# A change to a kernel

A Trainium2 kernel in Tile. Each change is traced through the code before it is run; then its result is given, and at the end why.

## The inputs

From the reference program:

~~~python
D_MODEL = 1024
BATCH = 1
SEQ = 512
DEPTH = 1
HEAD_DIM = 64
A_HEADS = 8
B_HEADS = 8
IDX_HEADS = 8
IDX_DIM = 64
DILATED_PATTERNS = ((128, 1), (512, 4), (2048, 16))
TOPK_MAX = 256
D_A = A_HEADS * HEAD_DIM
D_B = B_HEADS * HEAD_DIM
D_FF = ((8 * D_MODEL + 767) // 768) * 256
ROPE_THETA = 10000.0
RMS_EPS = 1e-6
BLOCK = 128
ATTN_SCALE = HEAD_DIM ** -0.5
IDX_SCALE = (IDX_DIM ** -0.5) * (IDX_HEADS ** -0.5)
IN_SPLITS = (D_A, D_A, D_A, D_B, HEAD_DIM, HEAD_DIM, IDX_HEADS * IDX_DIM, IDX_DIM, IDX_HEADS, D_MODEL, D_MODEL)
IN_OFFSETS = tuple(int(o) for o in np.cumsum(IN_SPLITS)[:-1])
D_IN = int(sum(IN_SPLITS))
kernel_name = 'hybrid_dilated_dsa_gated_block'
_drawn_inputs = setup_inputs
def setup_inputs(seed: int = 0) -> dict:
    key = jax.random.key(seed)
    ks = jax.random.split(key, 12)
    f32 = jnp.float32
    def dense(k, shape, fan_in):
        return jax.random.normal(k, shape, f32) * fan_in ** -0.5
    def gain(k, shape):
        return 1.0 + 0.02 * jax.random.normal(k, shape, f32)
    return {
        'x': jax.random.normal(ks[0], (BATCH, SEQ, D_MODEL), f32),
        'norm_mix': gain(ks[1], (DEPTH, D_MODEL)),
        'w_in': dense(ks[2], (DEPTH, D_MODEL, D_IN), D_MODEL),
        'w_up_a': dense(ks[3], (DEPTH, D_A, D_MODEL), D_A),
        'w_up_b': dense(ks[4], (DEPTH, D_B, D_MODEL), D_B),
        'w_out': dense(ks[5], (DEPTH, D_MODEL, D_MODEL), D_MODEL),
        'norm_ffn': gain(ks[6], (DEPTH, D_MODEL)),
        'w_gate': dense(ks[7], (DEPTH, D_MODEL, D_FF), D_MODEL),
        'w_up': dense(ks[8], (DEPTH, D_MODEL, D_FF), D_MODEL),
        'w_down': dense(ks[9], (DEPTH, D_FF, D_MODEL), D_FF),
        'norm_final': gain(ks[10], (D_MODEL,)),
    }
def setup_inputs(seed=0):
    import zlib
    import numpy as np
    out = dict(_drawn_inputs(seed))
    spreads = {}
    factors = {'norm_mix': 4.492, 'norm_ffn': 3.75, 'norm_final': 2.921}
    for name, (base, spread) in spreads.items():
        noise = np.random.default_rng([zlib.crc32(name.encode()), seed]).standard_normal(out[name].shape)
        drawn = base * np.exp(spread * noise) if base else spread * noise
        out[name] = __import__('jax').numpy.asarray(drawn.astype(out[name].dtype))
    for name, factor in factors.items():
        out[name] = (out[name] * factor).astype(out[name].dtype)
    return out
~~~

## The kernel

This version passes the check below.

~~~python
import math
from contextlib import ExitStack, contextmanager
import numpy as np
import concourse.bass as bass
import concourse.tile as tile
from concourse import mybir
from concourse._compat import with_exitstack
from concourse.masks import make_identity
F32 = mybir.dt.float32
F32R = mybir.dt.float32r
AF = mybir.ActivationFunctionType
ALU = mybir.AluOpType
P = 128
T = 512
D = 1024
KT = D // P
NB = T // P
HD = 64
NH = 8
DFF = 2816
NF = DFF // P
D_IN = 4808
TOPK = 128
EPS = 1e-6
NEG = -1.0e30
LOWEST = -3.0e38
ATTN_SCALE = HD ** -0.5
IDX_SCALE = (64 ** -0.5) * (8 ** -0.5)
QA, KA, VA, QB, KB, VB, QI, KI, WI, GA, GB = (
    0, 512, 1024, 1536, 2048, 2112, 2176, 2688, 2752, 2760, 3784)
@with_exitstack
def hybrid_block(ctx: ExitStack, tc: tile.TileContext, x, norm_mix, w_in, w_up_a, w_up_b, w_out,
                 norm_ffn, w_gate, w_up, w_down, norm_final, c_rope, c_ropeT, c_mask, out):
    nc = tc.nc
    x2 = x.rearrange("b t d -> (b t) d")
    out2 = out.rearrange("b t d -> (b t) d")
    win, wua, wub, wo = w_in[0], w_up_a[0], w_up_b[0], w_out[0]
    wg, wu, wd = w_gate[0], w_up[0], w_down[0]
    const = ctx.enter_context(tc.tile_pool(name="const", bufs=1))
    kp = ctx.enter_context(tc.tile_pool(name="kp", bufs=1))
    small = ctx.enter_context(tc.tile_pool(name="small", bufs=4))
    at_stack = ExitStack()
    wp = ctx.enter_context(tc.tile_pool(name="wp", bufs=1))
    ap = at_stack.enter_context(tc.tile_pool(name="ap", bufs=1))
    levels = {}
    @contextmanager
    def level(n):
        saved = tc.cur_priority
        tc.cur_priority = levels.get(n, 1000000 * n)
        try:
            yield
        finally:
            levels[n] = tc.cur_priority
            tc.cur_priority = saved
    def k2(dt=F32, name="k2"):
        return kp.tile([P, 512], dt, tag="k2", bufs=K2, name=name)
    K2 = 39
    RAW, WB = 5, 8
    NFP = 12
    TKL = 4
    VAB = 3
    LOWB = 1
    PRE = 2
    DV = 0
    LEAD = 8
    GAT = (1, 2, 5)
    UPA = 4
    RES = 4
    NQB = 20
    SW1, SW2 = (0,), (1,)
    SQD = (0, 1)
    WPER = (1, 0, 1)
    NWARM = 12
    W2A = 4
    SPB2 = 2
    PH = (-1,)
    IA, IB, IC = 3, 3, 3
    W2B = 4
    GSX, GSQ = 1, nc.sync
    WB0 = 2
    GTF = 1
    NSB = 2
    SQ = {0: (), 1: (0, 1), 2: (2, 3)}
    GROUPS = ((0,), (1,), (2, 3))
    KLP = 1
    SPA = (3, 3, 2, 1)
    SPB = 3
    TK = (1, 1, 1)
    DVE_T = 99
    MARGIN = 3
    ET = mybir.EngineType
    MENG = {ET.PE, ET.DVE, ET.Activation, ET.Pool}
    RT1, RT2, RT3 = 1, 1, 1
    PLO = [(0, 1)]
    PLOA = (1,)
    YB = 4
    DOTF = 1.0
    ident = const.tile([P, P], F32, name="ident")
    make_identity(nc, ident)
    xs = []
    tc.cur_priority = 1000000
    def load_x(b):
        halves = []
        for h in range(2):
            t = k2(name=f"x_{b}_{h}")
            nc.sync.dma_start(t, x2[b * P:(b + 1) * P, h * 512:(h + 1) * 512])
            halves.append(t)
        return halves
    WMAX = 512
    cnt = [0]
    MAN = [False]
    class Chunk:
        def __init__(self, src, cols, kts=KT, per=2, pool_lo=None):
            self.cols, self.kts, self.per, self.pool_lo = cols, kts, per, pool_lo
            self.n = sum(c for _, c in cols)
            self.sv = src.rearrange("(k p) c -> p k c", p=P)
            self.res, self.pending, self.fetched = [], None, []
        def done(self):
            return len(self.res) == self.kts and self.pending is None
        def view(self, tile_):
            return tile_[:, :self.per * self.n].rearrange("p (a c) -> p a c", a=self.per)
        def fetch(self):
            k0 = len(self.res) + self.per * len(self.fetched)
            raw = self.view(wp.tile([P, WMAX], F32, tag="raw", bufs=RAW, name="raw"))
            o = 0
            for c0, cn in self.cols:
                nc.sync.dma_start(raw[:, :, o:o + cn], self.sv[:, k0:k0 + self.per, c0:c0 + cn])
                o += cn
            self.fetched.append(raw)
        def more(self):
            if self.pending:
                raw, hi, lo = self.pending
                cnt[0] += 1
                who = self.pool_lo or PLO[0]
                eng = nc.gpsimd if who[cnt[0] % len(who)] else nc.vector
                eng.tensor_tensor(lo, raw, hi.bitcast(F32), op=ALU.subtract)
                self.pending = None
                return
            if not self.fetched:
                self.fetch()
            raw = self.fetched.pop(0)
            hi = self.view(wp.tile([P, WMAX], F32R, tag="whi", bufs=WB, name="whi"))
            lo = self.view(wp.tile([P, WMAX], F32R, tag="wlo", bufs=WB, name="wlo"))
            nc.scalar.activation(hi, raw, AF.Copy)
            self.res += [(hi[:, j], lo[:, j]) for j in range(self.per)]
            self.pending = (raw, hi, lo)
        def __getitem__(self, k):
            while k >= len(self.res) or (self.pending and k >= len(self.res) - self.per):
                self.more()
            return self.res[k]
    def chunk(*args, **kw):
        c = Chunk(*args, **kw)
        while not c.done():
            c.more()
        return c
    coming = []
    def ahead():
        while coming and coming[0].done():
            coming.pop(0)
        if coming:
            coming[0].more()
    def stream(*args, **kw):
        c = Chunk(*args, **kw)
        return lambda: c
    def mm3(o, l, r, start, stop):
        nc.tensor.matmul(o, l[0], r[0], start=start, stop=False)
        nc.tensor.matmul(o, l[1], r[0], start=False, stop=False)
        nc.tensor.matmul(o, l[0], r[1], start=False, stop=stop)
    ps = ctx.enter_context(tc.tile_pool(name="ps", bufs=1, space=bass.MemoryType.PSUM))
    def acc(name="acc"):
        return ps.tile([P, 512], F32, tag="acc", bufs=3, name=name)
    def trp(name="tr"):
        return ps.tile([P, 512], F32, tag="tr", bufs=2, name=name)
    def sps(name="s"):
        return ps.tile([P, 512], F32, tag="s", bufs=3, name=name)
    gs = const.tile([16, P], F32, name="gs")
    start = ExitStack()
    start.enter_context(tc.manual_schedule())
    warm = const.tile([P, 1], F32, name="warm")
    nc.scalar.activation(warm, ident[:, 0:1], AF.Sqrt)
    if GSX:
        xs.append(load_x(0))
    GSQ.dma_start(gs[0:8, :], norm_mix.rearrange("o (k p) -> (o k) p", p=P))
    GSQ.dma_start(gs[8:16, :], norm_ffn.rearrange("o (k p) -> (o k) p", p=P))
    if not GSX:
        xs.append(load_x(0))
    W_I1 = Chunk(win, [(QI, 256)], pool_lo=SW1)
    W_I2 = Chunk(win, [(QI + 256, 328)], per=1, pool_lo=SW2)
    for i in range(4):
        W_I1.fetch()
    for b in range(1, NB):
        xs.append(load_x(b))
    W_I2.fetch()
    rope = k2(name="rope").rearrange("p (b s d) -> p b s d", b=NB, s=2)
    nc.sync.dma_start(rope, c_rope)
    ropeT = ap.tile([P, 2, 512], F32, name="ropeT")
    wt = acc("warm")
    for _ in range(NWARM):
        nc.tensor.transpose(wt[:, :P], ident, ident)
    gT = const.tile([P, 16], F32, name="gT")
    def turn_g():
        gp = acc("gp")
        nc.tensor.transpose(gp[:, :16], gs, ident[:16, :16])
        nc.vector.tensor_copy(gT, gp[:, :16])
    if GTF:
        turn_g()
    def rstd_of(v, n, name, r=None, scaled=False):
        q = [small.tile([P, n], F32, tag=f"rstd{i}", name=f"{name}_{i}") for i in range(3)]
        t = small.tile([P, n], F32, tag="rstd_t", name=f"{name}_t")
        nc.scalar.activation(q[0], v, AF.Sqrt)
        nc.vector.reciprocal(q[0], q[0])
        for i, three in ((0, 3.0), (1, 12.0)):
            if n == 1:
                nc.vector.scalar_tensor_tensor(t, q[i], v, q[i], op0=ALU.mult, op1=ALU.mult)
            else:
                nc.vector.tensor_tensor(t, q[i], q[i], op=ALU.mult)
                nc.vector.tensor_tensor(t, t, v, op=ALU.mult)
            nc.vector.scalar_tensor_tensor(q[i + 1], t, three, q[i], op0=ALU.subtract, op1=ALU.mult)
        if scaled:
            return q[2]
        r = const.tile([P, n], F32, name=f"{name}_r") if r is None else r
        nc.vector.tensor_scalar(r, q[2], 0.0625, None, op0=ALU.mult)
        return r
    def mean_sq(s0, s1, n, name):
        v = small.tile([P, n], F32, tag="rstd_v", name=f"{name}_v")
        nc.vector.tensor_scalar(v, s0, 1.0 / D, EPS, op0=ALU.mult, op1=ALU.add)
        nc.vector.scalar_tensor_tensor(v, s1, 1.0 / D, v, op0=ALU.mult, op1=ALU.add)
        return v
    def row_bcast(r, name, alloc, pool=None):
        p_ = alloc("rb")
        for b in range(NB):
            nc.tensor.transpose(p_[:, b * P:(b + 1) * P], r[:, b:b + 1].to_broadcast([P, P]), ident)
        t = pool.tile([P, 512], F32, name=name) if pool else k2(name=name)
        nc.vector.tensor_copy(t, p_)
        return t
    hT = [(k2(F32R, f"hTh{k}"), k2(F32R, f"hTl{k}")) for k in range(KT)]
    rs1 = const.tile([P, NB], F32, name="rs1")
    def turn_x(bs, kk):
        n = len(bs)
        p_ = [alloc("xT") for alloc in ((trp, sps) if kk else (sps, trp))]
        for j in range(4):
            for i, b in enumerate(bs):
                k = kk + j
                nc.tensor.transpose(p_[j % 2][:, (j // 2 * n + i) * P:(j // 2 * n + i + 1) * P],
                                    xs[b][k // 4][:, (k % 4) * P:(k % 4 + 1) * P], ident)
        return p_
    def split_x(p_, bs, kk):
        n = len(bs)
        c = slice(bs[0] * P, (bs[-1] + 1) * P)
        for j in range(4):
            k = kk + j
            hi, lo = hT[k]
            src = p_[j % 2][:, j // 2 * n * P:(j // 2 + 1) * n * P]
            nc.scalar.activation(hi[:, c], src, AF.Copy, scale=gT[:, k:k + 1])
            nc.vector.scalar_tensor_tensor(lo[:, c], src, gT[:, k:k + 1], hi[:, c].bitcast(F32), op0=ALU.mult, op1=ALU.subtract)
            yield
    ssh = const.tile([P, NB, 2], F32, name="ssh")
    def square_x(b):
        for h in range(2):
            jk = ap.tile([P, 512], F32, tag="sm", bufs=4, name="junk")
            if SQD[h]:
                nc.vector.scalar_tensor_tensor(jk, xs[b][h], 1.0, xs[b][h], op0=ALU.mult, op1=ALU.mult, accum_out=ssh[:, b, h:h + 1])
            else:
                nc.scalar.activation(jk, xs[b][h], AF.Square, accum_out=ssh[:, b, h:h + 1])
    queue, later = [], []
    debt = [0.0]
    def defer(n, fn):
        if MAN[0]:
            later.append([n, fn])
        else:
            fn()
    def settle(n=1):
        for _ in range(n):
            for e in later:
                e[0] -= 1
            while any(e[0] <= 0 for e in later):
                i = next(i for i, e in enumerate(later) if e[0] <= 0)
                later.pop(i)[1]()
    def run_part():
        cost, part = queue.pop(0)
        part()
        settle()
        if MAN[0]:
            ahead()
        topk_some(TK[2])
        debt[0] -= cost
    def fill(us):
        debt[0] += us
        with level(3):
            while queue and debt[0] > 0:
                run_part()
        if not queue:
            debt[0] = min(debt[0], 0.0)
    def drain(until=0):
        with level(3):
            while len(queue) > until:
                run_part()
            if not queue:
                settle(9)
        debt[0] = 0.0
    def proj_parts(get_w, n, b, done, alloc=None):
        p_ = []
        def part(k0):
            if k0 == 0:
                p_.append((alloc or acc)("proj"))
            W = get_w()
            for k in range(k0, k0 + 4):
                hi, lo = hT[k]
                mm3(p_[0][:, :n], (hi[:, b * P:(b + 1) * P], lo[:, b * P:(b + 1) * P]), W[k], k == 0, k == KT - 1)
            if k0 + 4 == KT:
                done(p_[0])
        return [(12 * n / 2400, lambda k0=k0: part(k0)) for k0 in (0, 4)]
    def lazily(make):
        got = []
        def get():
            if not got:
                got.append(make())
            return got[0]
        return get
    def rope_to(z, src, nh, b):
        r = rs1[:, b:b + 1]
        s3 = src.rearrange("p (h d) -> p h d", d=HD)
        if nh <= 4:
            t1 = k2(name="t1")
            t1, t2 = t1[:, :nh * HD], t1[:, 256:256 + nh * HD]
        else:
            t1, t2 = k2(name="t1")[:, :nh * HD], k2(name="t2")[:, :nh * HD]
        t13 = t1.rearrange("p (h d) -> p h d", d=HD)
        t23 = t2.rearrange("p (h d) -> p h d", d=HD)
        C = rope[:, b, 0, :].unsqueeze(1).to_broadcast([P, nh, HD])
        Sn = rope[:, b, 1, 0:32].unsqueeze(1).to_broadcast([P, nh, 32])
        Sp = rope[:, b, 1, 32:64].unsqueeze(1).to_broadcast([P, nh, 32])
        nc.vector.scalar_tensor_tensor(t13, s3, r, C, op0=ALU.mult, op1=ALU.mult)
        nc.vector.scalar_tensor_tensor(t23[:, :, 0:32], s3[:, :, 32:64], r, Sn, op0=ALU.mult, op1=ALU.mult)
        nc.vector.scalar_tensor_tensor(t23[:, :, 32:64], s3[:, :, 0:32], r, Sp, op0=ALU.mult, op1=ALU.mult)
        nc.gpsimd.tensor_tensor(z, t1, t2, op=ALU.add)
    HALF = [slice(0, 64), slice(64, 128)]
    HALF = [slice(0, 64), slice(64, 128)]
    def queries(z, name):
        q = [k2(F32R, f"{name}{h}") for h in range(2)]
        for h, r in enumerate(HALF):
            nc.scalar.activation(q[h][r, :], z[r, :], AF.Copy)
        def low():
            for h, r in enumerate(HALF):
                nc.vector.tensor_tensor(q[h][HALF[1 - h], :], z[r, :], q[h][r, :].bitcast(F32), op=ALU.subtract)
        defer(1, low)
        return q
    def key_pair(z, name):
        hi, lo = k2(F32R, name + "h"), k2(F32R, name + "l")
        nc.scalar.activation(hi, z, AF.Copy)
        nc.vector.tensor_tensor(lo, z, hi.bitcast(F32), op=ALU.subtract)
        return (hi, hi), (lo, lo)
    def keys(z, name):
        hi, lo = [[k2(F32R, f"{name}{h}{x}") for h in range(2)] for x in "hl"]
        for h, r in enumerate(HALF):
            nc.scalar.activation(hi[h][r, :], z[r, :], AF.Copy)
            nc.scalar.activation(hi[h][HALF[1 - h], :], z[r, :], AF.Copy)
        def low():
            for h, r in enumerate(HALF):
                (nc.gpsimd if KLP else nc.vector).tensor_tensor(lo[h][r, :], z[r, :], hi[h][r, :].bitcast(F32), op=ALU.subtract)
                nc.scalar.activation(lo[h][HALF[1 - h], :], lo[h][r, :].bitcast(F32), AF.Copy)
        defer(1, low)
        return hi, lo
    def key_twice(z, name):
        hi, lo = k2(F32R, name + "h"), k2(F32R, name + "l")
        r = HALF[0]
        for o in HALF:
            nc.scalar.activation(hi[o, :], z[r, :], AF.Copy)
        def low():
            for o in HALF:
                nc.vector.tensor_tensor(lo[o, :], z[r, :], hi[r, :].bitcast(F32), op=ALU.subtract)
        defer(1, low)
        return (hi, hi), (lo, lo)
    def heads_T(zs, slot, name):
        p_ = acc(name)
        for b in range(NB):
            nc.tensor.transpose(p_[:, b * P:(b + 1) * P], zs[b][:, slot * P:(slot + 1) * P], ident)
        return p_
    def slot_parts(get_w, m, done):
        p_ = []
        def part(k0):
            if k0 == 0:
                p_.append(acc("slot"))
            W = get_w()
            for k in range(k0, k0 + 2):
                mm3(p_[0], (W[k][0][:, m * P:(m + 1) * P], W[k][1][:, m * P:(m + 1) * P]), hT[k], k == 0, k == KT - 1)
            if k0 + 2 == KT:
                done(p_[0])
        return [(6 * 512 / 2400, lambda k0=k0: part(k0)) for k0 in range(0, KT, 2)]
    def rope_T(p_, rows, then):
        raw, sw, z = kp.tile([P, 512], F32, tag="rp", bufs=2, name="raw"), k2(name="sw"), k2(name="z")
        nc.scalar.activation(raw, p_, AF.Copy)
        for i in range(rows // 32):
            o = 32 * (i ^ 1)
            nc.sync.dma_start(sw[32 * i:32 * i + 32, :], raw[o:o + 32, :])
        r = slice(0, rows)
        def straight():
            (nc.vector if RT1 else nc.gpsimd).tensor_tensor(z[r, :], raw[r, :], ropeT[r, 0, :], op=ALU.mult)
        def crossed():
            (nc.vector if RT2 else nc.gpsimd).tensor_tensor(sw[r, :], sw[r, :], ropeT[r, 1, :], op=ALU.mult)
            (nc.vector if RT3 else nc.gpsimd).tensor_tensor(z[r, :], z[r, :], sw[r, :], op=ALU.add)
            defer(1, lambda: then(z))
        defer(1, straight)
        defer(3, crossed)
        return raw
    def idx_parts(res, tiles):
        zs = lazily(lambda: [k2(name=f"z1_{b}") for b in range(2)] + [k2(name=f"z2_{b}") for b in range(NB)])
        z1 = lambda b: zs()[b // 2][:, (b % 2) * 256:(b % 2 + 1) * 256]
        z2 = lambda b: zs()[2 + b][:, :384]
        def done1(p_, b):
            rope_to(z1(b), p_[:, :256], 4, b)
        def done2(p_, b):
            rope_to(z2(b)[:, :320], p_[:, :320], 5, b)
            nc.gpsimd.tensor_copy(z2(b)[:, 320:384], z2(b)[:, 256:320])
            nc.vector.tensor_scalar(tiles[:, b, :], p_[:, 320:328], rs1[:, b:b + 1], IDX_SCALE, op0=ALU.mult, op1=ALU.mult)
        first = [proj_parts(lambda: W_I1, 256, b, lambda p_, b=b: roped.append(lambda: done1(p_, b)), sps if b >= SPB2 else None) for b in range(NB)]
        second = [proj_parts(lambda: W_I2, 328, b, lambda p_, b=b: done2(p_, b)) for b in range(NB)]
        def turn(i, z, slot):
            return [(0.43, lambda: res.__setitem__(i, (queries if i else key_pair)(heads_T([z(b) for b in range(NB)], slot, f"idx{i}"), f"idx{i}")))]
        return (first, second, [turn(1, z1, 0), turn(2, z1, 1)], [turn(0, z2, 2), turn(3, z2, 0), turn(4, z2, 1)])
    def mqa_parts(res):
        ws = [stream(win, [(QB + 256 * c, 256)]) for c in range(2)] + [stream(win, [(KB, 128)], per=4)]
        def done_q(i, p_):
            rope_T(p_, P, lambda z: res.__setitem__(1 + i, queries(z, f"qB{i}")))
        def done_kv(p_):
            kv.append(rope_T(p_, HD, lambda z: res.__setitem__(0, key_twice(z, "kB"))))
        def turn_v():
            t_ = acc("vT")
            for b in range(NB):
                nc.tensor.transpose(t_[:, b * HD:(b + 1) * HD], kv[0][HALF[1], b * P:(b + 1) * P], ident[HALF[1], HALF[1]])
            v = vb()
            for b in range(NB):
                src = t_[:, b * HD:(b + 1) * HD]
                nc.scalar.activation(v[:, b, 0:64], src, AF.Copy, scale=rs1[:, b:b + 1])
                nc.vector.scalar_tensor_tensor(v[:, b, 64:128], src, rs1[:, b:b + 1],
                                               v[:, b, 0:64].bitcast(F32), op0=ALU.mult, op1=ALU.subtract)
        kv = []
        return ([slot_parts(ws[2], 0, done_kv)] +
                [slot_parts(ws[i // 2], i % 2, lambda p_, i=i: done_q(i, p_)) for i in range(4)], [(0.43, turn_v)], ws)
    va = {}
    def va_parts(c):
        get_w = stream(win, [(VA + 256 * c, 256)])
        def done(p_, b):
            for pr in (2 * c, 2 * c + 1):
                if b == 0:
                    va[pr] = ap.tile([P, NB, 2, P], F32R, tag="va", bufs=VAB, name=f"va{pr}")
                src = p_[:, pr % 2 * P:(pr % 2 + 1) * P].rearrange("p (s d) -> p s d", s=2)
                vh, vl = va[pr][:, b, :, 0:64], va[pr][:, b, :, 64:128]
                nc.scalar.activation(vh, src, AF.Copy, scale=rs1[:, b:b + 1])
                defer(1, lambda vl=vl, src=src, vh=vh: nc.vector.scalar_tensor_tensor(
                    vl, src, rs1[:, b:b + 1], vh.bitcast(F32), op0=ALU.mult, op1=ALU.subtract))
        return [proj_parts(get_w, 256, b, lambda p_, b=b: done(p_, b)) for b in range(NB)], get_w
    qkA = {}
    def qka_parts(pr):
        get_w = stream(win, [(QA + P * pr, P), (KA + P * pr, P)])
        qkA[pr] = {}
        def done(m, p_):
            rope_T(p_, P, lambda z: qkA[pr].__setitem__(m, (keys if m else queries)(z, f"qk{m}A{pr}")))
        return [slot_parts(get_w, m, lambda p_, m=m: done(m, p_)) for m in range(2)], get_w
    def gate_parts(base, c, store):
        get_w = stream(win, [(base + c * 256, 256)])
        def part(m, k0, p_):
            if k0 == 0:
                p_.append(acc("gate"))
            W = get_w()
            for k in range(k0, k0 + 2):
                l = (W[k][0][:, m * P:(m + 1) * P], W[k][1][:, m * P:(m + 1) * P])
                mm3(p_[0], l, hT[k], k == 0, k == KT - 1)
            if k0 + 2 == KT:
                t = k2(name="gate")
                nc.vector.tensor_tensor(t, p_[0], rb1[0], op=ALU.mult)
                defer(1, lambda: nc.scalar.activation(t, t, AF.Tanh, scale=0.5))
                store.append(t)
        res = []
        for m in range(2):
            p_ = []
            res.append([(6 * 512 / 2400, lambda m=m, k0=k0, p_=p_: part(m, k0, p_)) for k0 in range(0, KT, 2)])
        return res, get_w
    def flat(*lists):
        return [x for l in lists for x in l]
    def qk(o, q, k, half, b, w):
        qs = slice(b * P, (b + 1) * P)
        return [(o[:, :w], q[half][:, qs], part[half][:, :w]) for part in k]
    def qk_units(units, name):
        tiles = [sps(name) for _ in units]
        mms = [qk(t, q, k, half, b, (b + 1) * P) for t, (q, k, half, b) in zip(tiles, units)]
        for i in range(2):
            for m in mms:
                nc.tensor.matmul(*m[i], start=i == 0, stop=i == 1)
        return tiles
    zero = const.tile([P, P], F32, name="zero")
    nc.gpsimd.memset(zero, 0.0)
    maskb = {0: const.tile([P, P], F32, name="maskb0")}
    nc.gpsimd.affine_select(out=maskb[0], in_=zero, compare_op=ALU.is_ge, fill=NEG, base=0,
                            pattern=[[-1, P]], channel_multiplier=1)
    top, cur = {}, {}
    def topk_ops():
        for r in range(TOPK // 8):
            for b in (3, 2, 1):
                src = score[b] if r == 0 else cur[b]
                yield nc.vector.max(top[b][:, 8 * r:8 * r + 8], src[:, :(b + 1) * P])
            if r < TOPK // 8 - 1:
                for b in (3, 2, 1):
                    w = (b + 1) * P
                    src = score[b] if r == 0 else cur[b]
                    yield nc.vector.match_replace(cur[b][:, :w], top[b][:, 8 * r:8 * r + 8], src[:, :w], LOWEST)
        for b in (3, 2, 1):
            w = (b + 1) * P
            thr = top[b][:, TOPK - 1:TOPK]
            need = small.tile([P, 1], F32, name="need")
            e0 = ap.tile([P, TOPK], F32, tag="e0", bufs=1, name="e0")
            yield nc.vector.tensor_scalar(e0, top[b], thr, None, op0=ALU.is_equal, op1=ALU.add, accum_out=need)
            eq = ap.tile([P, 512], F32, tag="eq", bufs=1, name="eq")[:, :w]
            yield nc.vector.tensor_scalar(eq, score[b][:, :w], thr, None, op0=ALU.is_equal)
            cs = cur[b][:, :w]
            yield nc.vector.tensor_tensor_scan(cs, eq, eq, 0.0, op0=ALU.add, op1=ALU.bypass)
            yield nc.vector.scalar_tensor_tensor(eq, cs, need, eq, op0=ALU.is_le, op1=ALU.mult)
            yield nc.vector.scalar_tensor_tensor(eq, score[b][:, :w], thr, eq, op0=ALU.is_gt, op1=ALU.add)
            yield nc.vector.tensor_scalar(score[b][:, :w], eq, 1.0, -NEG, op0=ALU.subtract, op1=ALU.mult)
            maskb[b] = score[b]
    topk = []
    def topk_some(n):
        with level(TKL):
            for _ in range(n):
                if topk and next(topk[0], None) is None:
                    topk.clear()
    PTW = 3 * 384 + 512
    def pt_view(t, j0, n, c0, c):
        v = bass.AP(tensor=t.tensor, offset=t.offset + j0 * 384 + c0, ap=[t.ap[0], [384, n], [1, c]])
        return v
    class Head:
        def __init__(self, q, k, half, mask, v, store):
            self.q, self.k, self.half, self.mask, self.v, self.store = q, k, half, mask, v, store
            self.ph = self.pl = None
        def softmax(self, p_, b):
            w = (b + 1) * P
            sm = ap.tile([P, 512], F32, tag="sm", bufs=4, name="sm")[:, :w]
            st = small.tile([P, 3], F32, name="st", bufs=8)
            nc.vector.tensor_tensor_reduce(sm, p_[:, :w], self.mask(b), -ATTN_SCALE, 3.0e38, ALU.add, ALU.min, st[:, 0:1])
            nc.scalar.activation(sm, sm, AF.Exp, bias=st[:, 0:1], scale=-1.0, accum_out=st[:, 1:2])
            return sm, st
        def normalise(self, sm, st):
            nc.vector.reciprocal(st[:, 2:3], st[:, 1:2])
            nc.gpsimd.tensor_scalar(sm, sm, st[:, 2:3], 1.0, op0=ALU.mult, op1=ALU.mult)
        def turn(self, sm, b):
            if self.ph is None:
                self.ph = ap.tile([P, PTW], F32R, tag="pth", bufs=2, name="pth")
                self.pl = ap.tile([P, PTW], F32R, tag="ptl", bufs=2, name="ptl")
            t_ = trp("pT")
            for j in range(b + 1):
                nc.tensor.transpose(t_[:, j * P:(j + 1) * P], sm[:, j * P:(j + 1) * P], ident)
            oh = pt_view(self.ph, 0, b + 1, b * P, P)
            ol = pt_view(self.pl, 0, b + 1, b * P, P)
            t3 = t_[:, :(b + 1) * P].rearrange("p (j c) -> p j c", c=P)
            nc.scalar.activation(oh, t3, AF.Copy)
            return lambda: nc.vector.tensor_tensor(ol, t3, oh.bitcast(F32), op=ALU.subtract)
        def values(self):
            y = sps("y")
            for j in range(NB):
                ph, pl = (t[:, j * 512:j * 384 + 512] for t in (self.ph, self.pl))
                v = self.v(j)
                if j == NB - 1:
                    nc.tensor.matmul(y[0:64, j * P:], v[:, 0:64], pl, start=False, stop=False)
                nc.tensor.matmul(y[:, j * P:], v, ph, start=j == 0, stop=j == NB - 1)
                if j < NB - 1:
                    nc.tensor.matmul(y[0:64, j * P:], v[:, 0:64], pl, start=False, stop=False)
            low = ap.tile([64, 512], F32, tag="low", bufs=LOWB, name="low")
            nc.scalar.activation(low, y[64:128, :], AF.Copy)
            to = self.store()
            return lambda: nc.vector.tensor_tensor(to, y[0:64, :], low, op=ALU.add)
    heads = {}
    turning, ready = [], []
    def attn_step(t, make, us):
        units = []
        for half, u in ((0, t), (1, t - 2)):
            if 0 <= u < 32:
                if u % 4 == 0:
                    heads[half] = make(u // 4, half)
                units.append((heads[half], 3 - u % 4))
        with level(2):
            tiles = qk_units([(h.q, h.k, h.half, b) for h, b in units], "sc") if units else []
            new = [(h, *h.softmax(p_, b), b) for (h, b), p_ in zip(units, tiles)]
            topk_some(TK[0])
            late = [h.values() for h in ready]
            ready.clear()
            for h, sm, st, b in turning:
                late.append(h.turn(sm, b))
                if b == 0:
                    ready.append(h)
            for h, sm, st, b in new:
                h.normalise(sm, st)
            for fn in late:
                topk_some(TK[1])
                fn()
            turning[:] = new
        fill(us)
    def split(y):
        yh, yl = k2(F32R, "yh"), k2(F32R, "yl")
        nc.scalar.activation(yh, y, AF.Copy)
        nc.vector.tensor_tensor(yl, y, yh.bitcast(F32), op=ALU.subtract)
        return yh, yl
    def up_tile(W, y, m, p_):
        for k in range(4):
            l = (W[k][0][:, m * P:(m + 1) * P], W[k][1][:, m * P:(m + 1) * P])
            mm3(p_, l, y[k], k == 0, k == 3)
        return p_
    def up_parts(get_w, y, m, j):
        p_ = []
        def part(k0):
            if k0 == 0:
                p_.append(acc("up"))
            W = get_w()
            for k in range(k0, k0 + 2):
                mm3(p_[0], (W[k][0][:, j * P:(j + 1) * P], W[k][1][:, j * P:(j + 1) * P]), y[k], k == 0, k == 3)
            if k0 == 2:
                nc.vector.scalar_tensor_tensor(mA[m], mA[m], 1.0, p_[0], op0=ALU.add, op1=ALU.mult)
        return [(6 * 512 / 2400, lambda k0=k0: part(k0)) for k0 in (0, 2)]
    yA, yB = {}, {}
    mA, mB, mT = [], [], []
    vb = lazily(lambda: ap.tile([P, NB, P], F32R, name="vb"))
    def head_of(pr, half):
        rows = HALF[half]
        def store():
            if half == 0:
                if pr < 4:
                    yA[pr] = kp.tile([P, 512], F32, tag="y", bufs=YB, name=f"A{pr}y")
                else:
                    yB[pr - 4] = ap.tile([P, 512], F32, tag="eq" if pr == 7 else "cur", bufs=1 if pr == 7 else 3, name=f"B{pr}y")
            return (yA[pr] if pr < 4 else yB[pr - 4])[rows, :]
        if pr < 4:
            q, k = qkA[pr][0], qkA[pr][1]
            return Head(q, k, half, lambda b: lc[:, (3 - b) * P:], lambda j: va[pr][:, j, half], store)
        return Head(bT[pr - 3], bT[0], half, lambda b: maskb[b][:, :(b + 1) * P], lambda j: vb()[:, j], store)
    wis = const.tile([P, NB, 8], F32, name="wis")
    idxT, bT = {}, {}
    roped = []
    first, second, turn1, turn2 = idx_parts(idxT, wis)
    (V0, _), (P0, _) = va_parts(0), qka_parts(0)
    def weights(n, limit):
        for _ in range(n):
            if not W_I1.done():
                W_I1.more()
            elif len(W_I2.res) < limit or W_I2.pending:
                W_I2.more()
    def turns(bs):
        return [(lambda kk=kk: turned.append((turn_x(bs, kk), kk))) for kk in (0, 4)]
    turned = []
    for t in turns(GROUPS[0]):
        t()
    if not GTF:
        turn_g()
    for bs, after in zip(GROUPS, GROUPS[1:] + ((),)):
        if bs[0] == 0:
            weights(WB0, 0)
        for p_, kk in turned:
            for _ in split_x(p_, bs, kk):
                weights(WPER[bs[0]], 4 if bs[0] else 0)
        turned.clear()
        todo = turns(after) if after else []
        for b in bs:
            for _, part in first[b]:
                part()
                if todo:
                    todo.pop(0)()
        for b in SQ[bs[0]]:
            square_x(b)
    weights(W2A, 8)
    rstd_of(mean_sq(ssh[:, :, 0], ssh[:, :, 1], NB, "rs1"), NB, "rs1", rs1)
    weights(W2B, 8)
    for f in roped:
        f()
        weights(2, 8)
    start.close()
    pe_order = ExitStack()
    pe_order.enter_context(tc.manual_schedule(engines={mybir.EngineType.PE}))
    nc.sync.dma_start(ropeT, c_ropeT)
    queue += flat(*second[:NSB])
    drain()
    rb1 = [row_bcast(rs1, "rb1", acc)]
    for i in range(2):
        nc.gpsimd.tensor_tensor(ropeT[:, i, :], ropeT[:, i, :], rb1[0], op=ALU.mult)
    queue += flat(turn1[0], *second[NSB:NSB + 1], turn1[1], *second[NSB + 1:], P0[0][:IA], turn2[0], P0[0][IA:IB], turn2[1], P0[0][IB:IC], turn2[2], P0[0][IC:])
    drain()
    lc = ap.tile([P, 512], F32, name="lc")
    nc.sync.dma_start(lc, c_mask)
    queue += flat(P0[1], *V0)
    score = {}
    for b in (3, 2, 1):
        w = (b + 1) * P
        score[b] = sc = ap.tile([P, 512], F32, tag="score", bufs=3, name=f"score{b}")
        sp = k2(name="scorep") if PH[0] >= 0 else None
        for hp in range(4):
            for s, p_ in enumerate(qk_units([(idxT[1 + hp], idxT[0], s, b) for s in range(2)], "dots")):
                h = 2 * hp + s
                rl = ap.tile([P, 512], F32, tag="sm", bufs=4, name="relu")
                nc.scalar.activation(rl[:, :w], p_[:, :w], AF.Relu)
                eng, to = (nc.gpsimd, sp) if h in PH else (nc.vector, sc)
                if h == 0 or h == PH[0]:
                    eng.tensor_scalar(to[:, :w], rl[:, :w], wis[:, b, h:h + 1], 1.0, op0=ALU.mult, op1=ALU.mult)
                else:
                    eng.scalar_tensor_tensor(to[:, :w], rl[:, :w], wis[:, b, h:h + 1], to[:, :w], op0=ALU.mult, op1=ALU.add)
                if sp is not None and h == NH - 1:
                    nc.vector.tensor_tensor(sc[:, :w], sc[:, :w], sp[:, :w], op=ALU.add)
            fill(DOTF)
        nc.gpsimd.affine_select(out=sc[:, b * P:w], in_=sc[:, b * P:w], compare_op=ALU.is_ge, fill=LOWEST, base=0,
                                pattern=[[-1, P]], channel_multiplier=1)
    drain()
    for b in (3, 2, 1):
        top[b] = const.tile([P, TOPK], F32, name=f"top{b}")
        cur[b] = ap.tile([P, 512], F32, tag="cur", bufs=3, name=f"cur{b}")
    topk.append(topk_ops())
    PLO[0] = PLOA
    (P1, w1), (P2, w2), (P3, w3) = [qka_parts(pr) for pr in (1, 2, 3)]
    V1, wv1 = va_parts(1)
    B, TV, (*wq, wkv) = mqa_parts(bT)
    G, wg_ = zip(*[gate_parts(base, c, store) for base, store in ((GA, mA), (GB, mB)) for c in range(4)])
    seq = [flat(*P1), flat(*P2), flat(*P3), B[0], flat(*V1), flat(*B[1:3]), flat(*B[3:], TV)]
    for i, at in enumerate(GAT):
        seq[at] = seq[at] + flat(*G[i])
    queue += flat(*seq)
    order = [c() for c in (w1, w2, w3, wkv, wv1, *wq, *wg_)]
    for g in G[len(GAT):]:
        queue += flat(*g)
    yS = []
    for c in range(UPA):
        get_u = stream(wua, [(c * 256, 256)], kts=4)
        order.append(get_u())
        for j in range(2):
            queue += up_parts(get_u, yS, 2 * c + j, j)
    if UPA:
        def split_a(i):
            return (0.0, lambda: yS.append(split(yA[i])))
        at = len(queue) - 4 * UPA
        for i in range(4):
            queue.insert(at - SPA[i] + i, split_a(i))
        def split_b(i):
            return (0.0, lambda: yBs.append(split(yB[i])))
        at = len(queue) - SPB
        for i in range(3):
            queue.insert(at + i, split_b(i))
    yBs = []
    total = len(queue)
    until = {t: total - queue.index(part) - 1 for t, part in ((3, P1[1][-1]), (7, P2[1][-1]), (11, V1[3][-1]), (15, TV[0]))}
    until = {t: n - MARGIN for t, n in until.items()}
    until[16] = until[15]
    coming += order
    with level(3):
        for _ in range(LEAD):
            ahead()
    drain(total - queue.index(P1[0][PRE]) - 1)
    dv_order = ExitStack()
    if DV:
        dv_order.enter_context(tc.manual_schedule(engines=MENG))
        MAN[0] = True
    else:
        topk_some(999)
    costs = sum(c for c, _ in queue[:len(queue) - until[16]])
    qa = costs / 15.5
    qb = sum(c for c, _ in queue[len(queue) - until[16]:len(queue) - RES]) / NQB
    for t in range(36):
        if t in until and len(queue) > until[t]:
            drain(until[t])
        if t == 16:
            topk_some(999)
        if t == DVE_T:
            dv_order.close()
            MAN[0] = False
        attn_step(t, head_of, qa if t < 16 else qb)
        if t == 34:
            drain(RES)
    with level(2):
        for fn in [h.values() for h in ready]:
            fn()
    drain()
    dv_order.close()
    MAN[0] = False
    pe_order.close()
    tc.cur_priority = 8000000
    PLO[0] = (0, 1)
    x1 = [load_x(b) for b in range(NB)]
    yA = yS or [split(yA[i]) for i in range(4)]
    for c in range(UPA, 4):
        U = chunk(wua, [(c * 256, 256)], kts=4)
        for j in range(2):
            t = mA[2 * c + j]
            u_ = up_tile(U, yA, j, acc("up"))
            nc.vector.scalar_tensor_tensor(t, t, 1.0, u_, op0=ALU.add, op1=ALU.mult)
    yB = yBs + [split(yB[i]) for i in range(len(yBs), 4)]
    for c in range(4):
        U = chunk(wub, [(c * 256, 256)], kts=4)
        us = [acc("up") for j in range(2)]
        for ks in ((0, 1, 2), (3,)):
            for j in range(2):
                for k in ks:
                    mm3(us[j], (U[k][0][:, j * P:(j + 1) * P], U[k][1][:, j * P:(j + 1) * P]), yB[k], k == 0, k == 3)
        for j in range(2):
            m = 2 * c + j
            t, t2, u_ = mA[m], mB[m], us[j]
            nc.vector.scalar_tensor_tensor(t2, t2, 1.0, u_, op0=ALU.add, op1=ALU.mult)
            nc.vector.tensor_tensor(t, t, t2, op=ALU.add)
            hi, lo = k2(F32R, f"mh{m}"), k2(F32R, f"ml{m}")
            nc.scalar.activation(hi, t, AF.Copy)
            nc.vector.tensor_tensor(lo, t, hi.bitcast(F32), op=ALU.subtract)
            mT.append((hi, lo))
    at_stack.close()
    fp = ctx.enter_context(tc.tile_pool(name="fp", bufs=1))
    ssh2 = const.tile([P, NB, 2], F32, name="ssh2")
    XT = (acc, trp)
    h2 = []
    for h in range(2):
        W = chunk(wo, [(512 * h, 512)], per=1)
        po = [alloc("x1") for alloc in ((sps, sps, sps, trp) if h == 0 else (trp, sps, sps, sps))]
        for k in range(KT):
            for b in range(NB):
                mm3(po[b], (mT[k][0][:, b * P:(b + 1) * P], mT[k][1][:, b * P:(b + 1) * P]), W[k], k == 0, k == KT - 1)
        for b in range(NB):
            nc.vector.scalar_tensor_tensor(x1[b][h], po[b], 0.5, x1[b][h], op0=ALU.mult, op1=ALU.add)
        for k in range(4 * h, 4 * h + 4):
            t_ = (XT[h])("x1T")
            for b in range(NB):
                nc.tensor.transpose(t_[:, b * P:(b + 1) * P], x1[b][h][:, (k % 4) * P:(k % 4 + 1) * P], ident)
            hi, lo = k2(F32R, f"h2h{k}"), k2(F32R, f"h2l{k}")
            nc.scalar.activation(hi, t_, AF.Copy, scale=gT[:, 8 + k:9 + k])
            nc.vector.scalar_tensor_tensor(lo, t_, gT[:, 8 + k:9 + k], hi.bitcast(F32), op0=ALU.mult, op1=ALU.subtract)
            h2.append((hi, lo))
        for b in range(NB):
            jk = k2(name="junk")
            nc.scalar.activation(jk, x1[b][h], AF.Square, accum_out=ssh2[:, b, h:h + 1])
    rs2 = rstd_of(mean_sq(ssh2[:, :, 0], ssh2[:, :, 1], NB, "rs2"), NB, "rs2")
    rb2 = row_bcast(rs2, "rb2", trp, fp)
    gF = fp.tile([P, D], F32, name="gF")
    actT = []
    for f in range(0, NF, 2):
        G = []
        W = chunk(wg, [(f * P, 256)])
        for j in range(2):
            p_ = acc("g")
            for k in range(KT):
                mm3(p_, (W[k][0][:, j * P:(j + 1) * P], W[k][1][:, j * P:(j + 1) * P]), h2[k], k == 0, k == KT - 1)
            g = fp.tile([P, 512], F32, tag="g", bufs=3, name="g")
            nc.vector.tensor_tensor(g, p_, rb2, op=ALU.mult)
            nc.scalar.activation(g, g, AF.Silu)
            G.append(g)
        W = chunk(wu, [(f * P, 256)])
        for j in range(2):
            p_ = acc("u")
            for k in range(KT):
                mm3(p_, (W[k][0][:, j * P:(j + 1) * P], W[k][1][:, j * P:(j + 1) * P]), h2[k], k == 0, k == KT - 1)
            u = fp.tile([P, 512], F32, tag="u", bufs=2, name="u")
            nc.vector.tensor_tensor(u, p_, rb2, op=ALU.mult)
            nc.vector.tensor_tensor(u, u, G[j], op=ALU.mult)
            if f < NFP:
                hi, lo = fp.tile([P, 512], F32R, name=f"ah{f + j}"), fp.tile([P, 512], F32R, name=f"al{f + j}")
            else:
                tag = "y" if f + j >= NF - 2 else "rp" if f + j == NF - 3 else "k2"
                hi, lo = [kp.tile([P, 512], F32R, tag=tag, bufs={"y": YB, "rp": 2, "k2": K2}[tag], name=f"a{n}{f + j}") for n in "hl"]
            nc.scalar.activation(hi, u, AF.Copy)
            nc.vector.tensor_tensor(lo, u, hi.bitcast(F32), op=ALU.subtract)
            actT.append((hi, lo))
    nc.sync.dma_start(gF, bass.AP(tensor=norm_final.tensor, offset=norm_final.offset, ap=[[0, P], [1, D]]))
    banks = [trp, trp, sps, sps, sps, acc, acc, acc]
    po = {(b, h): banks[2 * b + h](f"o{b}{h}") for b in range(NB) for h in range(2)}
    LAST = 4
    W = {}
    for f in range(NF):
        for h in range(2):
            W[f, h] = chunk(wd[f * P:(f + 1) * P], [(512 * h, 512)], kts=1, per=1)[0]
        if f < NF - LAST:
            for b in range(NB):
                for h in range(2):
                    mm3(po[b, h], (actT[f][0][:, b * P:(b + 1) * P], actT[f][1][:, b * P:(b + 1) * P]), W[f, h], f == 0, False)
    for i in range(2):
        nc.gpsimd.tensor_scalar(gF[:, i * 512:(i + 1) * 512], gF[:, i * 512:(i + 1) * 512], 0.0625, 1.0, op0=ALU.mult, op1=ALU.mult)
    for b in range(NB):
        v = None
        for h in range(2):
            for f in range(NF - LAST, NF):
                mm3(po[b, h], (actT[f][0][:, b * P:(b + 1) * P], actT[f][1][:, b * P:(b + 1) * P]), W[f, h], False, f == NF - 1)
            o = x1[b][h]
            nc.vector.tensor_tensor(o, po[b, h], o, op=ALU.add)
            ss = small.tile([P, 1], F32, name="ss3")
            jk = fp.tile([P, 512], F32, tag="g", bufs=3, name="jk")
            nc.scalar.activation(jk, o, AF.Square, accum_out=ss)
            nc.gpsimd.tensor_tensor(o, o, gF[:, h * 512:(h + 1) * 512], op=ALU.mult)
            v2 = small.tile([P, 1], F32, name="v3")
            nc.vector.tensor_scalar(v2, ss, 1.0 / D, EPS if v is None else v, op0=ALU.mult, op1=ALU.add)
            v = v2
        rs3 = rstd_of(v, 1, f"rs3_{b}", scaled=True)
        nc.vector.tensor_scalar(x1[b][0], x1[b][0], rs3, None, op0=ALU.mult)
        nc.sync.dma_start(out2[b * P:(b + 1) * P, 0:512], x1[b][0])
        nc.scalar.activation(x1[b][1], x1[b][1], AF.Copy, scale=rs3)
        nc.sync.dma_start(out2[b * P:(b + 1) * P, 512:1024], x1[b][1])
def _constants():
    half = HD // 2
    inv = (10000.0 ** (-np.arange(half) / half)).astype(np.float32)
    ang = np.arange(T, dtype=np.float32)[:, None] * inv[None, :]
    c, s = np.cos(ang.astype(np.float64)), np.sin(ang.astype(np.float64))
    tab = np.stack([np.concatenate([c, c], 1), np.concatenate([-s, s], 1)], 1).astype(np.float32)
    tabT = np.ascontiguousarray(np.tile(tab.transpose(2, 1, 0), (2, 1, 1)))
    tab = np.ascontiguousarray(tab.reshape(NB, P, 2, HD).transpose(1, 0, 2, 3))
    d = 384 + np.arange(P)[:, None] - np.arange(512)[None, :]
    n = (d <= 128).astype(int) + (d % 4 == 0) + (d % 16 == 0)
    n[d < 0] = 0
    mask = np.where(n > 0, np.log(np.maximum(n, 1)) / ATTN_SCALE, NEG).astype(np.float32)
    return tab, tabT, mask
_INS = ['x', 'norm_mix', 'w_in', 'w_up_a', 'w_up_b', 'w_out', 'norm_ffn', 'w_gate', 'w_up', 'w_down', 'norm_final']
_OUTS = [((1, 512, 1024), 'float32')]
def kernel(**inputs):
    import concourse.bacc as _bacc
    from concourse.bass_utils import run_bass_kernel_spmd as _run
    nc = _bacc.Bacc("TRN2", target_bir_lowering=False, num_devices=1)
    arrays, args = {}, []
    c_rope, c_ropeT, c_mask = _constants()
    given = {name: np.ascontiguousarray(inputs[name]) for name in _INS}
    given.update(c_rope=c_rope, c_ropeT=c_ropeT, c_mask=c_mask)
    for name, a in given.items():
        arrays[f"in_{name}"] = a
        args.append(nc.dram_tensor(f"in_{name}", a.shape, mybir.dt.from_np(a.dtype), kind="ExternalInput").ap())
    for i, (shape, dtype) in enumerate(_OUTS):
        args.append(nc.dram_tensor(f"out_{i}", shape, mybir.dt.from_np(np.dtype(dtype)), kind="ExternalOutput").ap())
    with tile.TileContext(nc) as tc:
        hybrid_block(tc, *args)
    r = _run(nc, [arrays], core_ids=[0])
    return r.results[0]["out_0"]
~~~

## The check

Each version is built for the chip and then run in the instruction-level simulator with its race detector on. The run must end, and the outputs must be finite and agree with the reference within bounds. A version can fail by a data race, a semaphore race, a deadlock, NaN or inf, wrong values, a read of memory that it has not written, or a refusal by the build. The simulator fills memory that was never written with NaN and refuses most reads of bytes that still belong to an earlier tile. Tile gives a tile its slot at its first write; tiles of one tag take their slots in the order in which the code first writes them, while other ready work may be reordered; a deadlock over slots is found when the kernel is built.

## Change 1, to the kernel above

~~~diff
--- before.py
+++ after.py
@@ -280,8 +280,7 @@
         cost, part = queue.pop(0)
         part()
         settle()
-        if MAN[0]:
-            ahead()
+        ahead()
         topk_some(TK[2])
         debt[0] -= cost
     def fill(us):
@@ -672,7 +671,7 @@
         weights(2, 8)
     start.close()
     pe_order = ExitStack()
-    pe_order.enter_context(tc.manual_schedule(engines={mybir.EngineType.PE}))
+    pe_order.enter_context(tc.manual_schedule(engines={mybir.EngineType.PE, mybir.EngineType.SP}))
     nc.sync.dma_start(ropeT, c_ropeT)
     queue += flat(*second[:NSB])
     drain()
~~~

### Trace

1. Hunk 1, in `run_part`: `ahead()` loses its guard `if MAN[0]`, so each queued part may advance `coming[0]` by one `more()`. It touches tags "raw" (RAW = 5), "whi" and "wlo" (WB = 8 each). Hunk 2: `manual_schedule(engines={PE, SP})` also holds the SP queue in code order until `pe_order.close()`. It touches the DMAs for ropeT, lc, the weight raws and the four-way swaps in `rope_T`. No shape, bank or operand changes.

2. When does `ahead()` act? `coming = []` stays empty until `coming += order`, so the parts of `second`, turn1, P0, turn2, P0[1] and V0 see a no-op. Before the change DV = 0 left MAN[0] False, so only the LEAD = 8 calls ever ran ahead. Now every later part runs it.

3. Order of supply against order of use. Supply: `order = [... (w1, w2, w3, wkv, wv1, *wq, *wg_)]`. Use: seq[0] = P1, and `GAT = (1, 2, 5)` makes seq[1] = P2 + G[0] and seq[2] = P3 + G[1]. PE therefore runs P1, P2, G0, P3, G1, B[0]. In supply, w3 and wkv stand before g0; in use, g0 comes before both. Can tiles of w3 and wkv starve g0?

4. Size of each step. With kts = 8 and per = 2, a chunk makes 4 hi and 4 lo tiles; `more()` alternates the hi step and the pending lo step, so a chunk takes 8 calls. wkv has per = 4, hence 2 tiles and 4 calls. `slot_parts` and each m of `gate_parts` give 4 parts, so P1, P2 and G0 have 8 parts each.

5. First trips. LEAD's 8 calls finish w1: whi tiles 1-4. P1's 8 parts (three through the PRE drain, the rest through drain or fill, all via `run_part`) each give one call. The first pops w1 and starts w2; the eighth finishes w2: tiles 5-8, all eight slots used. P2's 8 parts finish w3: tiles 9-12. These replace w1's tiles, whose last readers are in P1[1], earlier on PE. So far every slot wait is met by earlier PE work, and no cycle exists.

6. Middle trips, G0 with m = 0. Part k0 = 0 reads W[0], W[1]; `__getitem__` makes g0 tile 0 (tile 13, in w2 tile 0's slot, free after P2[1]). Then `ahead()` makes wkv hi 0 (tile 14). Part k0 = 2: g0 tile 1 (tile 15), then wkv lo 0. Part k0 = 4: g0 tile 2 (tile 16), then wkv hi 1 (tile 17). With w2 gone, the live whi tiles before 17 are w3 ×4, wkv ×1 and g0 ×3, which is 8 of 8.

7. Who could free a slot for tile 17, and after it for g0 tile 3 (tile 18)? w3's tiles are read by P3's `mm3`, after G0. wkv's are read in B[0], later still. g0 tiles 0-2 are read again by m = 1, whose matmuls follow G0's m = 0, k0 = 6 part. That part needs g0 tile 3. PE is in code order under `manual_schedule`, so it cannot pass over k0 = 6 to reach m = 1 or P3. ScalarE's `nc.scalar.activation(hi, raw, AF.Copy)` for g0 tile 3 has no slot.

8. Could other scheduling rescue it? Dropping the tag order between 17 and 18 would not help: g0 tile 3 itself still finds w3 ×4, wkv hi 0 and g0 ×3 holding eight slots, all first written earlier in code. Nor can P3 be brought forward, since PE order is fixed. The wlo tag repeats the pattern with the same WB = 8. The cycle is closed: g0 tile 3 waits for a release, every release waits for PE, PE waits for g0 tile 3.

9. Remaining place, SP order. The first raw fetches of P1 and P2 need only ScalarE and the lo subtraction to free a slot. `rope_T`'s swap DMAs wait on raw written by ScalarE from a finished slot's PSUM; those results precede in PE order. Up to the G0 stall nothing on SP waits on something behind it. After the stall the raws back up, and in-order SP only leaves more work behind it; that adds no earlier fault.

10. Correctness of values is not in question: each tile is still written before it is read, and the chunk data are the same. No race arises, since Tile places the semaphores. The one fault met is the slot cycle at G0's fourth part, independent of schedule, and the build should find it. Forecast: deadlock over the "whi" slots.

Verdict before the run: it deadlocks (chance of passing: 3 in 100).

### Result

The version deadlocked.

~~~text
DeadlockException: Deadlock detected!
Tile whi_1602 (needed by I-1604, InstActivation from kernel.py::144) is waiting for a slot of tag 'whi' (without tag= or offset=, a tile's tag is its name) of pool 'wp' (bufs=8); all of that tag's slots are held by whi_1393, whi_1412, whi_1449, whi_1492, whi_1528, whi_1540, whi_1545, whi_1590.
Tile raw_1714 (needed by I-1715, InstDMACopy from kernel.py::127) is waiting for a slot of tag 'raw' (without tag= or offset=, a tile's tag is its name) of pool 'wp' (bufs=5); all of that tag's slots are held by raw_1600, raw_1605, raw_1628, raw_1646, raw_1696.
If the tiles on a line above must be live at the same time, raise bufs= for their tag or give some of them another tag.
  line 920, in kernel: with tile.TileContext(nc) as tc:
~~~

## Trying a fix

Steps 3 and 7 found it: whi_1602 is likely wkv's second tile, tile 17 there, and whi_1393 to whi_1590 are the eight holders; raw_1714 only backs up behind it. `order` must list chunks as PE uses them, so the `ahead()` and SP changes stay.

~~~diff
--- before.py
+++ after.py
@@ -718,5 +718,5 @@
         seq[at] = seq[at] + flat(*G[i])
     queue += flat(*seq)
-    order = [c() for c in (w1, w2, w3, wkv, wv1, *wq, *wg_)]
+    order = [c() for c in (w1, w2, wg_[0], w3, wg_[1], wkv, wv1, wq[0], wg_[2], wq[1], *wg_[3:])]
     for g in G[len(GAT):]:
         queue += flat(*g)
~~~

Each chunk now has as many parts as `more()` calls, so supply stays 8 calls, four tiles, ahead and fits WB = 8. TV and the four `split_a` parts add calls; by then the oldest gate tiles have had their last reads earlier on PE. Raw slots then free in code order, which in-order SP can follow. The remaining risk is another slot or SP wait that the first deadlock hid; the count makes that unlikely. Chance of passing: 88 in 100.

The patched version passed the check.

The run confirms that listing chunks in order of use removes the slot cycle with both hunks kept; neither hunk ran alone, so the SP hunk is not proven separately, and the patched version was not run on a chip. The patch cures the fault and gives up the place that w3, wkv, wv1 and the two wq chunks had in `order` ahead of all the gate chunks. "`order` must list" is too strong: moving the gates later through `GAT` could also match the sequences. Tile 17's identity is inferred.

## Why change 1 failed

Prefetched tiles sharing one tag need a supply order that a code-ordered engine can drain: the tiles first written before a needed tile and held for later parts, plus those needed now, have to fit in `bufs`. The check's statement gives the rule that a tag's tiles are first written in code order. In the passing kernel `DV = 0` kept `MAN[0]` false, so after `LEAD` the chunks were made on demand.

On a chip. The build stops while the instructions are being ordered, so no program exists and nothing reaches a chip.

The trace in hindsight. Step 6 decided it with its count to "8 of 8", after step 3 had set supply order against use order; both hold. `LEAD` plus the 8 parts each of P1 and P2 give 24 calls, hence 12 tiles, so step 6's numbering from tile 13 is right. The passing run of the patched version, which changes the `order` line alone, bears out the answer that steps 6 and 7 give to step 3's question. It also fits step 9's reading that in-order SP adds no earlier fault. Step 8's claim that dropping the tag order would not help was not run.

To carry over. When a change lets prefetching run through a shared slot tag, compare the prefetch order with the order in which a fixed-order engine consumes the tiles. At each place where they differ, add up the tiles held for later use and those needed now, against bufs.
